# A change to a kernel

A Trainium2 kernel in raw Bass. Each change is traced through the code before it is run; then its result is given, and at the end why.

## The inputs

From the reference program:

~~~python
D_MODEL = 1024
BATCH = 1
SEQ = 512
DEPTH = 1
DEC_BATCH = 1
DEC_SEQ = 512
PAST_LEN = 128
HEAD_DIM = 64
MIX_WIDTH = D_MODEL
A_WIDTH = MIX_WIDTH // 2
B_WIDTH = MIX_WIDTH - A_WIDTH
A_HEADS = A_WIDTH // HEAD_DIM
A_KV_HEADS = A_HEADS // 4
A_GROUP = A_HEADS // A_KV_HEADS
B_HEADS = B_WIDTH // HEAD_DIM
Q_BLOCK = 128
GRID_W = 64
WIN_ROWS = 8
WIN_COLS = 16
ROPE_THETA = 10000.0
ROPE_AXIS_DIM = HEAD_DIM // 2
D_FF = 4 * D_MODEL
EPS = 1e-6
IN_COLS = A_WIDTH + 2 * A_KV_HEADS * HEAD_DIM + 3 * B_WIDTH
kernel_name = "hybrid_gqa_axialrope_natten_encoder"
_drawn_inputs = setup_inputs
def setup_inputs(seed: int = 0) -> dict:
    key = jax.random.key(seed)
    ks = jax.random.split(key, 16)
    f32 = jnp.float32
    def gain(k, shape):
        return (1.0 + 0.02 * jax.random.normal(k, shape)).astype(f32)
    def weight(k, shape, fan_in):
        return (jax.random.normal(k, shape) * fan_in ** -0.5).astype(f32)
    return {
        "x_prompt": jax.random.normal(ks[0], (BATCH, SEQ, D_MODEL), f32),
        "x_sample": jax.random.normal(ks[1], (DEC_BATCH, DEC_SEQ, D_MODEL), f32),
        "norm_attn_g": gain(ks[2], (DEPTH, D_MODEL)),
        "w_in": weight(ks[3], (DEPTH, D_MODEL, IN_COLS), D_MODEL),
        "q_norm_g": gain(ks[4], (DEPTH, HEAD_DIM)),
        "k_norm_g": gain(ks[5], (DEPTH, HEAD_DIM)),
        "nat_rel_bias": (0.1 * jax.random.normal(ks[6], (DEPTH, B_HEADS, 2 * WIN_ROWS - 1, 2 * WIN_COLS - 1))).astype(f32),
        "out_norm_a_g": gain(ks[7], (DEPTH, A_WIDTH)),
        "out_norm_b_g": gain(ks[8], (DEPTH, B_WIDTH)),
        "w_out": weight(ks[9], (DEPTH, MIX_WIDTH, D_MODEL), MIX_WIDTH),
        "norm_mlp_g": gain(ks[10], (DEPTH, D_MODEL)),
        "w_up": weight(ks[11], (DEPTH, D_MODEL, D_FF), D_MODEL),
        "w_down": weight(ks[12], (DEPTH, D_FF, D_MODEL), D_FF),
        "final_norm_g": gain(ks[13], (D_MODEL,)),
    }
def setup_inputs(seed=0):
    import zlib
    import numpy as np
    out = dict(_drawn_inputs(seed))
    spreads = {}
    factors = {'q_norm_g': 5.538,
     'k_norm_g': 4.674,
     'out_norm_a_g': 5.317,
     'out_norm_b_g': 5.513,
     'norm_mlp_g': 3.856,
     'final_norm_g': 2.729}
    for name, (base, spread) in spreads.items():
        noise = np.random.default_rng([zlib.crc32(name.encode()), seed]).standard_normal(out[name].shape)
        drawn = base * np.exp(spread * noise) if base else spread * noise
        out[name] = __import__('jax').numpy.asarray(drawn.astype(out[name].dtype))
    for name, factor in factors.items():
        out[name] = (out[name] * factor).astype(out[name].dtype)
    return out
~~~

## The kernel

This version passes the check below. Parts that the changes do not touch are left out, as marked.

~~~python
from contextlib import ExitStack
import numpy as np
import concourse.bass as bass
from concourse import mybir
F32 = mybir.dt.float32
F32R = mybir.dt.float32r
ALU = mybir.AluOpType
ACT = mybir.ActivationFunctionType
AX_X = mybir.AxisListType.X
P = 128
D = 1024
SEQ = 512
NB = 2
TOK = NB * SEQ
NT = TOK // P
TPB = NT // NB
DT = D // P
HD = 64
AH, KVH, BH = 8, 2, 8
# ... lines 20 to 22 left out
FF = 4 * D
EPS = 1e-6
# ... lines 25 to 34 left out
BROW, BLEN, BPAD = 2 * WC - 1, 480, 7
# ... lines 36 to 40 left out
PC = 512
RAW_SLOTS = 4
W_SLOTS = 4
FC = 512
NCHUNK = FF // FC
# ... lines 46 to 61 left out
BIG = 3.0e38
# ... lines 63 to 111 left out
PIECE_OUT = N_PJ * DT
PIECE_UP = PIECE_OUT + N_OUT * DT
PIECE_DOWN = PIECE_UP + NB * DT
S_CH = NCHUNK
VERS = 7
PER_UP, PER_DOWN = DT, 2 * VERS
PER_CHUNK = PER_UP + PER_DOWN
# ... lines 119 to 130 stand in the diff
    first, second = (s // 2) % 2, s // 4
    half, b = (first, second) if c == 0 else (second, first)
# ... lines 133 to 142 stand in the diff
        return n
    c, k = divmod(n - PIECE_DOWN + PER_UP, PER_CHUNK)
    return PIECE_DOWN + (c - 1) * PER_UP + k
# ... lines 146 to 156 stand in the diff
              (2, 0): [6, 7], (2, 1): [6, 7]}
FIRST_WAVE = TPB
HSUM_AT = 3 * DT + 4 + 1
# ... lines 160 to 182 left out
def encoder_program(nc, xs_in, w_in, bias_tab, w_gains, final_gain, qk_gains, w_out, w_up, w_down,
                    rope_c, mask_c, ident_c, ys_out):
    with ExitStack() as ctx:
        def sb(name, shape, dt=F32, where=ctx):
            return where.enter_context(nc.sbuf_tensor(name, shape, dt))
        def sem(name):
            return ctx.enter_context(nc.semaphore(name))
# ... lines 190 to 198 left out
        b22 = sb("b22", [P, 2, PC], F32, space)
# ... lines 200 to 202 left out
        stat = sb("stat", [P, 4, NT, 2])
        half_ms = sb("half_ms", [P, NT])
        rms = sb("rms", [P, 4, NT, 2])
        rstd = sb("rstd", [P, 4, NT, 2])
        eps = sb("eps", [P, 1])
# ... lines 208 to 218 left out
        sqf = sb("sqf", [P, 4, 2, SEQ], F32, space)
        t1 = sb("t1", [P, 2, PC], F32, space)
        b11 = sb("b11", [P, 2, PC], F32, space)
# ... lines 222 to 230 left out
        b12 = sb("b12", [P, 2, PC], F32, space)
# ... lines 232 to 244 left out
        out_gain = sb("out_gain", [P, D], F32, space)
# ... lines 246 to 248 left out
        uv_hi = sb("uv_hi", [P, 5, 2, SEQ], F32R, space)
        uv_lo = sb("uv_lo", [P, 5, 2, SEQ], F32R, space)
# ... lines 251 to 253 left out
        s3 = sb("s3", [P, 2, SEQ], F32, space)
# ... lines 255 to 268 left out
        xr = sb("xr", [P, NT, D])
# ... lines 270 to 281 left out
        yo = sb("yo", [P, NT, D], F32, space)
# ... lines 283 to 288 left out
        xg_ready = sem("xg_ready")
        half_ready = sem("half_ready")
# ... lines 291 to 302 left out
        gain_landed = sem("gain_landed")
# ... lines 304 to 311 left out
        lo_split = sem("lo_split")
# ... lines 313 to 316 left out
        sumsq = sem("sumsq")
        rms_ready = sem("rms_ready")
        rstd_ready = sem("rstd_ready")
# ... lines 320 to 346 left out
        b_landed = [sem(f"b_landed{n}") for n in range(4)]
        t_done = sem("t_done")
        up_full = sem("up_full")
        down_full = sem("down_full")
        relu_done = sem("relu_done")
        sq_done = sem("sq_done")
        s3_done = sem("s3_done")
        s12_done = sem("s12_done")
# ... lines 355 to 361 stand in the diff
        early_out = sem("early_out")
        late_out = sem("late_out")
        block = ctx.enter_context(nc.Block())
        def over(ap, axis, n):
            shape = list(ap.shape)
# ... lines 367 to 371 left out
        def w_piece(n):
            blk, d = BLOCKS[n // DT], n % DT
            dram = {"w_in": w_in, "w_out": w_out, "w_up": w_up}[blk.weight]
            return dram[d * P:(d + 1) * P, blk.col0:blk.col0 + blk.width], blk.width
        def free_slot(eng, n):
# ... lines 377 to 382 left out
            elif k >= PER_UP:
                eng.wait_ge(down_full, full_down(c, (k - PER_UP) // 2, 3))
            elif k % 4 == 3:
                eng.wait_ge(up_full, full_up(c, k // 4 * 4 + 3))
            else:
                eng.wait_ge(w_used, PIECE_DOWN + (c - 1) * (PER_UP - 2) + k - k // 4 + 1)
        def up_part(w, slot, kt):
            return w[:, slot, kt * UC:(kt + 1) * UC]
        def b_tile(v, kt):
            return (b11, (b21_0, b21_1), b11, t1, b12, b22, (b21_0, b21_1))[v][kt][:, :] if v in (1, 6) else (
                b11, None, b11, t1, b12, b22)[v][:, kt, :]
        def u_source(name, kt):
            if name == "S3":
                return s3[:, kt, :]
            return sqf[:, {"A11": 0, "S2": 0, "A12": 1, "S4": 1, "S1": 2, "A22": 3}[name], kt, :]
# ... lines 398 to 403 left out
            else:
                eng.wait_ge(w_used, last_piece + 1)
        ACT0, DVE0 = 20, 20
# ... lines 407 to 412 stand in the diff
        def stk_at(head):
            return stk0 if head % STK_SLOTS == 0 else stk12[:, head % STK_SLOTS - 1, :, :]
        def copy_slot(head):
            return max(PREPS[PREP_NO["Q", head // 2]][0] + 3, TPB * (head - HD_SLOTS) + A0 + LAG_S + TPB + 1)
        @block.sync
        def _(sp):
            def load_x(t, dst, landed):
                sp.dma_start(dst, tok_rows(xs_in[t // TPB], t)).then_inc(landed, 16)
            def load_piece(n, src, width):
                raw = raw_no(n)
                if raw >= RAW_SLOTS:
# ... lines 424 to 426 left out
                    sp.wait_ge(lo_split, before + 1)
# ... lines 428 to 436 left out
            sp.dma_start(w_gain[:, :, :].rearrange("p m d -> p (m d)"), w_gains).then_inc(gain_landed, 16)
# ... lines 438 to 482 left out
            sp.wait_ge(w_used, PIECE_OUT - DT)
# ... lines 484 to 487 left out
            sp.wait_ge(lo_split, PIECE_OUT)
# ... lines 489 to 516 left out
            def load_b(c, n):
                r0, c0 = c * FC + (n // 2) * UC, (n % 2) * PC
                for kt in range(2):
                    dst = (b11[:, kt, :], b12[:, kt, :], (b21_0, b21_1)[kt][:, :], b22[:, kt, :])[n]
                    sp.dma_start(dst, w_down[r0 + kt * P:r0 + (kt + 1) * P, c0:c0 + PC]).then_inc(b_landed[n], 16)
# ... lines 522 to 531 left out
            for c in range(1, S_CH):
                if c == 1:
                    sp.wait_ge(w_used, PIECE_DOWN)
                    sp.dma_start(out_gain[:, :], final_gain.to_broadcast([P, D])).then_inc(gain_landed, 16)
                for p in range(4):
                    load_up(c, p)
                sp.wait_ge(t_done, 8 * c)
                for n, v in ((0, 2), (1, 4), (3, 5), (2, 6)):
                    sp.wait_ge(lo_split, down_piece(c - 1, v, 1) + 1)
# ... lines 541 to 543 left out
            for t in range(NT):
                for late, ready in ((False, early_out), (True, late_out)):
                    sp.wait_ge(ready, t + 1)
                    cols = half_of(t, late)
                    sp.dma_start(tok_rows(ys_out[t // TPB], t)[:, :, cols], yo[:, t, cols]).then_inc(y_stored, 16)
            sp.wait_ge(y_stored, 16 * 2 * NT)
        def norm_no(m, t):
            return m * NT + t - (TPB if m else 0)
# ... lines 552 to 565 left out
        SQ0 = [0, NT, 3 * NT, 4 * NT]
# ... lines 567 to 574 left out
        def act_square(act, m, t):
# ... lines 576 to 579 left out
            for g, (src, c0, c1) in enumerate(parts):
                nc.scalar.activation(norm_dst(m, t, c0, c1), src, ACT.Square,
                                     accum_out=stat[:, m, t, g:g + 1]).then_inc(sumsq, 1)
            n = len(parts)
            act.wait_ge(sumsq, SQ0[m] + (t + 1) * n)
            nc.scalar.activation(rms[:, m, t, 0:n], stat[:, m, t, 0:n], ACT.Sqrt, bias=eps[:, 0:1],
                                 scale=1.0 / (c1 - c0)).then_inc(rms_ready, 1)
# ... lines 587 to 600 left out
        def dve_norm(dve, m, t):
# ... lines 602 to 604 left out
            dve.wait_ge(rms_ready, e + 1)
            nc.vector.reciprocal(rstd[:, m, t, 0:n], rms[:, m, t, 0:n]).then_inc(rstd_ready, 1)
            dve.wait_ge(rstd_ready, e + 1)
# ... lines 608 to 610 left out
        def dve_hT_lo(dve, m, t):
            for j in range(2):
                dve.wait_ge(hT_hi_ready, 2 * (m * NT + t) + j + 1)
                nc.vector.tensor_tensor(hT_part(1, t, j),
                                        norm_bank(m, t, j)[:, :].rearrange("p (d q) -> p d q", q=P),
                                        hT_part(0, t, j).bitcast(F32), ALU.subtract).then_inc(hT_lo_ready, 1)
        def pe_norm(pe, m, t):
            e = m * NT + t
            nbanks = len(NORM_BANKS[m, t // TPB])
            pe.wait_ge(xn_ready, norm_no(m, t) + 1)
# ... lines 621 to 648 left out
        def act_split(act, n, slot, width=PC, g=None):
            split_waits_raw(act, n)
            free_slot(act, n)
            if n == 0:
                act.wait_ge(gain_landed, 16)
# ... lines 654 to 659 left out
        def dve_split(dve, n, slot, width=PC, g=None):
# ... lines 661 to 666 left out
            ins.then_inc(lo_split, 1)
# ... lines 668 to 695 left out
        def _(pe):
# ... lines 697 to 727 left out
            def run_block(i, bank_wait, also=None):
# ... lines 729 to 731 left out
                for k in range(FIRST_WAVE if i == 0 else 0, DT - 2 if paired else DT):
                    n = i * DT + k
                    pe.wait_ge(lo_split, n + 1)
                    products(n % W_SLOTS, k, DT - 1, kind, (h_hi, h_lo), blk.banks, blk.seqs, bank_wait, blk.width)
# ... lines 736 to 739 left out
                if paired:
                    pe.wait_ge(lo_split, (i + 1) * DT)
# ... lines 742 to 754 left out
            for i in range(TPB):
# ... lines 756 to 758 left out
                for k in range(i + 1):
                    if k == i:
                        pe.wait_ge(lo_split, i + 1)
# ... lines 762 to 935 left out
            def up(c):
                for p in range(PER_UP):
                    n = up_piece(c, p)
                    pe.wait_ge(lo_split, n + 1)
                    for s in range(p // 4 * 4, p // 4 * 4 + 4):
                        if p % 4 == 0:
                            pe.wait_ge(c_added, bank_added(c - 1, s))
                        jj, b = s % 2, s % 4 // 2
                        cols = slice(jj * P, (jj + 1) * P)
                        for kt in range(2):
                            k = p % 4 * 2 + kt
                            mm = three(ps[s][:, :], up_part(w_hi, n % W_SLOTS, kt)[:, cols],
                                       up_part(w_lo, n % W_SLOTS, kt)[:, cols], h_hi(k, b, 0, SEQ), h_lo(k, b, 0, SEQ),
                                       k == 0, k == DT - 1)
                        if p % 4 == 3:
                            mm.then_inc(up_full, 1)
                        elif s % 4 == 3:
# ... lines 953 to 961 stand in the diff
                    for kt in range(2):
                        slot = down_piece(c, v, kt) % W_SLOTS
                        tok = slice(t * P, (t + 1) * P)
                        mm = three(ps[bank0 + t][:, :], uv_hi[:, U_SLOT[name], kt, tok], uv_lo[:, U_SLOT[name], kt, tok],
                                   w_hi[:, slot, :], w_lo[:, slot, :], first and kt == 0, last and kt == 1,
                                   not first)
                    mm.then_inc(down_full, 1)
            def down_products(c):
                def added(v):
                    return lambda t: pe.wait_ge(c_added, add_no(c, v, t) + 1)
                product(c, 0, 0, lambda t: pe.wait_ge(relu_done, 8 * c + t + 1), True, True)
# ... lines 973 to 980 stand in the diff
                    up(c)
                down_products(c)
        @block.scalar
        def _(act):
            square = lambda m, t: act_square(act, m, t)
            hT_hi_of = lambda m, t: act_hT_hi(act, m, t)
            def take(i):
                blk = BLOCKS[i]
                for pos, bank in enumerate(blk.banks):
# ... lines 990 to 996 left out
                    wait_bank(act, FULL_BEFORE[i], pos, len(blk.banks), DT * (i + 1) - 1)
# ... lines 998 to 1003 left out
            def down_high(c, v, kt):
                n = down_piece(c, v, kt)
                if v in (0, 1, 5):
                    act.wait_ge(b_landed[{0: 0, 1: 2, 5: 3}[v]], 32 * (c + 1))
                else:
                    act.wait_ge(t_done, 8 * c + {3: 0, 4: 2, 2: 4, 6: 6}[v] + kt + 1)
                free_slot(act, n)
                nc.scalar.copy(w_hi[:, n % W_SLOTS, :], b_tile(v, kt)).then_inc(hi_split, 1)
            def up_high(c, p):
                n = up_piece(c, p)
                split_waits_raw(act, n)
                free_slot(act, n)
                for kt in range(2):
                    k = p % 4 * 2 + kt
                    ins = nc.scalar.mul(up_part(w_hi, n % W_SLOTS, kt), up_part(w_raw, raw_no(n) % RAW_SLOTS, kt),
                                        w_gain[:, 2, k:k + 1])
                ins.then_inc(hi_split, 1)
            def squares(c, s0, s1):
# ... lines 1022 to 1029 stand in the diff
                        i = N_PJ + N_OUT + s // 4
                        wait_bank(act, FULL_BEFORE[i], s % 4, FT, DT * (i + 1) - 1)
                    nc.scalar.activation(sqf[:, blk, kt, :], ps[s][:, :], ACT.Relu).then_inc(relu_done, 1)
                    act.wait_ge(relu_done, 8 * c + s + 1)
                    nc.scalar.activation(sqf[:, blk, kt, :], sqf[:, blk, kt, :], ACT.Square).then_inc(sq_done, 1)
            def u_high(c, name):
                for kt in range(2):
                    if name in ("A11", "A12", "A22"):
                        act.wait_ge(sq_done, square_no(c, {"A11": 0, "A12": 1, "A22": 3}[name], kt) + 1)
                    elif name == "S3":
                        act.wait_ge(s3_done, 2 * c + kt + 1)
                    elif name == "S4":
                        act.wait_ge(s4_done, 2 * c + kt + 1)
                    else:
# ... lines 1044 to 1050 stand in the diff
            def final_square(t, late):
# ... lines 1052 to 1057 stand in the diff
                squares(c, 0, 4)
                u_high(c, "A11")
                up_high(c, 7)
                u_high(c, "S3")
                down_high(c, 0, 0)
                down_high(c, 0, 1)
                down_high(c, 1, 0)
                squares(c, 4, 8)
                u_high(c, "A12")
                down_high(c, 1, 1)
            def chunk_down(c):
                u_high(c, "S2")
                down_high(c, 2, 0)
                down_high(c, 2, 1)
                u_high(c, "S1")
                if c == 0:
                    u_high(c, "S3")
# ... lines 1075 to 1099 stand in the diff
                rows = (slice(0, HD), slice(HD, P))[part]
                bank = ps[prep_bank(n)]
                if what == "K":
# ... lines 1103 to 1107 left out
            def run_blocks(i0, i1, at_end):
                for i in range(i0, i1):
                    for k in range(DT):
                        n = i * DT + k + W_SLOTS
                        if i == 0:
                            woven(BLOCKS[i], k, square, hT_hi_of)
                        if k == DT - 1:
                            at_end(i)
# ... lines 1116 to 1122 stand in the diff
                            act.wait_ge(hstat, 2 * NT)
                            nc.scalar.activation(hss[:, :, :], hss[:, :, :], ACT.Sqrt, bias=eps[:, 0:1],
                                                 scale=1.0 / HD).then_inc(hrms_ready, 1)
                            nc.scalar.activation(half_ms[:, 0:1], eps[:, 0:1], ACT.Exp)
# ... lines 1127 to 1130 left out
            nc.scalar.activation(half_ms[:, 0:1], eps[:, 0:1], ACT.Sqrt)
# ... lines 1132 to 1146 left out
            def exp_b(n):
# ... lines 1148 to 1150 left out
                nc.scalar.activation(probB[:, n % PROB_SLOTS, :], sB[:, n % SB_SLOTS, :], ACT.Exp,
                                     bias=negmax[:, 1, n:n + 1], scale=-1.0).then_inc(pB_ready, 1)
# ... lines 1153 to 1157 left out
            def y_square(i):
# ... lines 1159 to 1162 left out
                nc.scalar.activation(sqj[:, i % TPB, :].rearrange("p (g c) -> p g c", c=2 * HD), y_part(t, j),
                                     ACT.Square, accum_out=stat[:, 1, t, j:j + 1]).then_inc(sumsq, 1)
# ... lines 1165 to 1169 left out
            for s in range(NSLOT + 1):
# ... lines 1171 to 1181 left out
                if s == Y_RMS:
                    act.wait_ge(sumsq, SQ0[1] + 2 * TPB)
                    nc.scalar.activation(rms[:, 1, 0:TPB, :], stat[:, 1, 0:TPB, :], ACT.Sqrt, bias=eps[:, 0:1],
                                         scale=2.0 / D).then_inc(yrms_ready, 1)
# ... lines 1186 to 1191 left out
            def up0_end(i):
                if i == N_PJ + N_OUT:
                    squares(0, 0, 4)
# ... lines 1195 to 1214 stand in the diff
                    nc.scalar.mul(yo[:, t - 1, cols], yo[:, t - 1, cols], rstd[:, 3, t - 1, 0:1]).then_inc(early_out, 1)
        @block.vector
        def _(dve):
            norm = lambda m, t: dve_norm(dve, m, t)
            hT_lo_of = lambda m, t: dve_hT_lo(dve, m, t)
            def take(i):
                blk = BLOCKS[i]
                for pos, bank in enumerate(blk.banks):
# ... lines 1223 to 1229 left out
                    wait_bank(dve, FULL_BEFORE[i], pos, len(blk.banks), DT * (i + 1) - 1)
# ... lines 1231 to 1237 left out
            def add_residual(full_before, pos, nbanks, last_piece, bank, t, half):
                wait_bank(dve, full_before, pos, nbanks, last_piece)
                nc.vector.tensor_tensor(xr[:, t, half * PC:(half + 1) * PC], ps[bank][:, :],
                                        xr[:, t, half * PC:(half + 1) * PC], ALU.add).then_inc(dve_evac, 1)
            def down_low(c, v, kt):
                n = down_piece(c, v, kt)
                dve.wait_ge(hi_split, n + 1)
                nc.vector.tensor_tensor(w_lo[:, n % W_SLOTS, :], b_tile(v, kt), w_hi[:, n % W_SLOTS, :].bitcast(F32),
                                        ALU.subtract).then_inc(lo_split, 1)
            def up_low(c, p):
                n = up_piece(c, p)
                dve.wait_ge(hi_split, n + 1)
                for kt in range(2):
                    k = p % 4 * 2 + kt
                    ins = nc.vector.scalar_tensor_tensor(up_part(w_lo, n % W_SLOTS, kt),
                                                         up_part(w_raw, raw_no(n) % RAW_SLOTS, kt), w_gain[:, 2, k:k + 1],
                                                         up_part(w_hi, n % W_SLOTS, kt).bitcast(F32), ALU.mult,
                                                         ALU.subtract)
                ins.then_inc(lo_split, 1)
            def u_low(c, name):
                for kt in range(2):
# ... lines 1259 to 1264 stand in the diff
                nc.vector.tensor_tensor(sqf[:, 2, kt, :], sqf[:, 2, kt, :], sqf[:, 3, kt, :], ALU.add).then_inc(s12_done, 1)
            def sum_s2(c, kt):
                dve.wait_ge(s12_done, 4 * c + kt + 1)
                dve.wait_ge(uv_hi_ready, high_no(c, "A11", kt) + 1)
                nc.vector.tensor_tensor(sqf[:, 0, kt, :], sqf[:, 2, kt, :], sqf[:, 0, kt, :],
                                        ALU.subtract).then_inc(s12_done, 1)
            def add_x(c, v, tiles=range(TPB)):
                b, half = ((0, 0), (0, 0), (0, 1), (1, 1), (1, 1), (0, 1), (1, 0))[v]
                for t in tiles:
                    dve.wait_ge(down_full, full_down(c, v, t))
                    if v in (1, 4):
# ... lines 1276 to 1307 stand in the diff
                sum_s1(c, 1)
                down_low(c, 1, 1)
            def chunk_down(c):
# ... lines 1311 to 1331 stand in the diff
                up_low(c + 1, 2)
                up_low(c + 1, 3)
            def head_sums(t):
# ... lines 1335 to 1339 left out
                nc.vector.tensor_tensor(rt[:, 0, :], qk, qk, ALU.mult).then_inc(hstat, 1)
                dve.wait_ge(hstat, 2 * t + 1)
                nc.vector.tensor_reduce(hss[:, t, :], rt[:, 0, :].rearrange("p (h d) -> p h d", d=HD), AX_X,
                                        ALU.add).then_inc(hstat, 1)
            def head_reciprocals():
                dve.wait_ge(hrms_ready, 1)
                nc.vector.reciprocal(hss[:, :, :], hss[:, :, :]).then_inc(hstat_ready, 1)
            def prep_low(n, part):
# ... lines 1348 to 1352 left out
                if what == "K":
                    ins = nc.vector.tensor_tensor(k_lo1[m][rows, part, :], bank[rows, :],
                                                  k_hh[m][rows, part, :].bitcast(F32), ALU.subtract)
                else:
                    slot = m % PAIR_SLOTS
                    ins = nc.vector.scalar_tensor_tensor(q_hl[other, slot, part, :], bank[rows, :], QSCALE,
                                                         q_hl[rows, slot, part, :].bitcast(F32), ALU.mult,
                                                         ALU.subtract)
                if part == 1:
                    ins.then_inc(prep_lo, 1)
            def run_blocks(i0, i1, at_end):
                for i in range(i0, i1):
                    for k in range(DT):
                        n = i * DT + k + W_SLOTS
                        if i == 0:
                            woven(BLOCKS[i], k, norm, hT_lo_of)
                        if k == DT - 1:
                            at_end(i)
# ... lines 1371 to 1377 stand in the diff
                            head_sums(2 * (n - HSUM_AT))
                            head_sums(2 * (n - HSUM_AT) + 1)
                        if n == HSUM_AT + NT // 2 + 1:
# ... lines 1381 to 1406 left out
            def bias_max(n):
# ... lines 1408 to 1413 left out
                nc.vector.tensor_tensor_reduce(
                    sB[:, n % SB_SLOTS, :], ps[B_BANK][:, 0:KW], biasm[:, B_VARIANT[q], h, :],
                    scale=-1.0, scalar=BIG, op0=ALU.add, op1=ALU.min,
                    accum_out=negmax[:, 1, n:n + 1]).then_inc(maxB_ready, 1)
            outs = [0]
            def head_out(g, head):
# ... lines 1420 to 1431 left out
                nc.vector.reciprocal(pinv[:, n, :], o[:, :, s0]).then_inc(inv_ready, 1)
                dve.wait_ge(inv_ready, n + 1)
                y0 = TQA + h * HD if g == "A" else c0 + v0
                nc.vector.tensor_tensor(pj[:, b * TPB:(b + 1) * TPB, y0:y0 + HD], o[:, :, v0:v0 + HD],
                                        over(pinv[:, n, :], 2, HD), ALU.mult).then_inc(
                                            yA_written if g == "A" else yB_written, 1)
            def y_low(i):
                t, j = i // 2, i % 2
                dve.wait_ge(hT_hi_ready, 2 * NT + i + 1)
                nc.vector.tensor_tensor(hT_part(1, t, j), ps[PREP_BANK][:, :].rearrange("p (d q) -> p d q", q=P),
                                        hT_part(0, t, j).bitcast(F32), ALU.subtract).then_inc(hT_lo_ready, 1)
            for s in range(NSLOT + 1):
# ... lines 1444 to 1456 left out
                if s == Y_RECIP:
                    dve.wait_ge(yrms_ready, 1)
                    nc.vector.reciprocal(rstd[:, 1, 0:TPB, :], rms[:, 1, 0:TPB, :]).then_inc(yrstd_ready, 1)
# ... lines 1460 to 1464 left out
            def out_end(i):
                o = i - N_PJ
                dve.wait_ge(xr_landed[o // 2], 16 * TPB)
                for pos, bank in enumerate(BLOCKS[i].banks):
                    add_residual(FULL_BEFORE[i], pos, 4, DT * (i + 1) - 1, bank, (o // 2) * TPB + pos, o % 2)
            run_blocks(N_PJ, N_PJ + N_OUT, out_end)
            def up0_end(i):
                if i == N_PJ + N_OUT:
# ... lines 1473 to 1478 stand in the diff
            for c in range(S_CH):
                if c:
                    chunk_up(c)
                chunk_down(c)
        @block.gpsimd
        def _(pool):
# ... lines 1485 to 1489 left out
            nc.gpsimd.memset(eps[:, :], EPS).then_inc(eps_ready, 1)
# ... lines 1491 to 1511 left out
            for t in range(NT):
# ... lines 1513 to 1532 left out
                nc.gpsimd.tensor_tensor(pj[:, t, 0:TKA].rearrange("p (h g d) -> p g h d", g=2, d=HD),
                                        rt[:, 1, 0:TKA].rearrange(pair, g=2, d=HD),
                                        rt[:, 2, 0:TKA].rearrange(pair, g=2, d=HD), ALU.add).then_inc(rope_done, 1)
            def stage(pair):
# ... lines 1537 to 1546 left out
                nc.gpsimd.tensor_tensor(stg[:, 1, :], q, stg[:, 0, :].bitcast(F32), ALU.subtract)
                nc.gpsimd.tensor_tensor(stg[:, 3, :], k, stg[:, 2, :].bitcast(F32),
                                        ALU.subtract).then_inc(stg_ready, 1)
                pool.wait_ge(stg_ready, pair + 1)
            stage(0)
            pool.wait_ge(w_used, PIECE_OUT - DT)
# ... lines 1553 to 1556 left out
                stage(pair)
            pool.wait_ge(yrstd_ready, 1)
            for t in range(TPB):
# ... lines 1560 to 1579 stand in the diff
                for kt in range(2):
                    pool.wait_ge(lo_split, down_piece(c, 1, kt) + 1)
# ... lines 1582 to 1625 stand in the diff
    nc = bacc.Bacc("TRN2", target_bir_lowering=False, num_devices=1)
    arrays = {}
    def dram(name, a):
# ... lines 1629 to 1631 left out
    x = [dram(n, np.asarray(inputs[n]).reshape(SEQ, D)) for n in ("x_prompt", "x_sample")]
    w = {n: dram(n, np.asarray(inputs[n])[0]) for n in ("w_in", "w_out", "w_up", "w_down")}
    bias = np.asarray(inputs["nat_rel_bias"])[0, :, ::-1, ::-1].reshape(BH, -1)
    bias = np.pad(bias, ((0, 0), (BPAD, BLEN - BPAD - bias.shape[1])))
    out_norm = np.concatenate([np.asarray(inputs["out_norm_a_g"])[0], np.asarray(inputs["out_norm_b_g"])[0]])
    w_gains = np.stack([np.asarray(inputs["norm_attn_g"])[0], out_norm, np.asarray(inputs["norm_mlp_g"])[0]])
    w_gains = np.ascontiguousarray(w_gains.reshape(3, DT, P).transpose(2, 0, 1)).reshape(P, 3 * DT)
# ... lines 1639 to 1650 left out
~~~

## The check

Each version is built for the chip and then run in the instruction-level simulator with its race detector on. The run must end, and the outputs must be finite and agree with the reference within bounds. A version can fail by a data race, a semaphore race, a deadlock, NaN or inf, wrong values, a read of memory that it has not written, or a refusal by the build. The simulator fills memory that was never written with NaN and refuses most reads of bytes that still belong to an earlier tile. The race detector takes semaphore waits and drains, with what follows from them, as order. Queue order serves between TensorE's matmuls and transposes, except in the row-tile case below; on another engine it does not order a compute instruction's write after an earlier compute instruction's read, whatever the distance. It also counts as data races, when nothing orders them, two engines on one PSUM bank and 32-partition quadrant, reads included; two matmuls from different row tiles of one tiling mode into one bank and quadrant; and two Pool instructions in which different Q7 cores both read or both write the same 16 partitions, the cores being counted from each operand's start partition. A wait on an engine's compute instruction covers its earlier compute instructions. Most reads of SBUF or PSUM bytes last written under another tensor's name are refused, padding included.

## Change 1, to the kernel above

~~~diff
--- before.py
+++ after.py
@@ -119,12 +119,8 @@
 UC = FC // 2
 U_SLOT = {"A11": 0, "A12": 1, "S2": 2, "S1": 3, "S3": 4, "S4": 0, "A22": 1}
 PRODUCTS = ["A11", "A12", "S2", "S1", "S3", "S4", "A22"]
-POOL_LOW = ("S4", "A22")
 def hi_order(c):
     return ("A11 A12 S2 S1 S3 S4 A22" if c == 0 else "A11 S3 A12 S2 S1 S4 A22").split()
-def low_no(c, name, kt):
-    names = POOL_LOW if name in POOL_LOW else [x for x in hi_order(c) if x not in POOL_LOW]
-    return 2 * len(names) * c + 2 * list(names).index(name) + kt
 def high_no(c, name, kt):
     return 2 * VERS * c + 2 * hi_order(c).index(name) + kt
 def block_of(c, s):
@@ -133,10 +129,13 @@
     return 2 * b + half, s % 2
 def square_no(c, blk, kt):
     return 8 * c + [block_of(c, s) for s in range(8)].index((blk, kt))
+LAST_ORDER = (0, 1, 2, 3, 5, 4, 6)
+def place(c, v):
+    return LAST_ORDER.index(v) if c == NCHUNK - 1 else v
 def up_piece(c, p):
     return PIECE_DOWN + c * PER_CHUNK - PER_UP + p
 def down_piece(c, v, kt):
-    return up_piece(c, PER_UP) + 2 * v + kt
+    return up_piece(c, PER_UP) + 2 * place(c, v) + kt
 DOWN_PIECES = {down_piece(c, v, kt) for c in range(S_CH) for v in range(VERS) for kt in range(2)}
 def raw_no(n):
     if n < PIECE_DOWN:
@@ -146,11 +145,11 @@
 def full_up(c, s):
     return 8 * (c - 1) + s + 1
 def add_no(c, v, t):
-    return TPB * (VERS * c + v) + t
+    return TPB * (VERS * c + place(c, v)) + t
 def bank_added(c, bank):
     return add_no(c, 6 if bank < 4 else 5, bank % 4) + 1
 def full_down(c, v, t):
-    return 4 * (VERS * c + v) + t + 1
+    return 4 * (VERS * c + place(c, v)) + t + 1
 FULL_BEFORE = [sum(len(x.banks) - 1 for x in BLOCKS[:i]) for i in range(len(BLOCKS) + 1)]
 FULL_DOWN = FULL_BEFORE[-1]
 NORM_BANKS = {(0, 0): [4, 5, 6, 7], (0, 1): [4, 5, 6, 7], (1, 0): [0, 1, 2, 3], (1, 1): [6, 7],
@@ -355,7 +354,6 @@
         s4_done = sem("s4_done")
         uv_hi_ready = sem("uv_hi_ready")
         uv_lo_ready = sem("uv_lo_ready")
-        uv_lo_pool = sem("uv_lo_pool")
         c_added = sem("c_added")
         u_hi_ready = sem("u_hi_ready")
         u_lo_ready = sem("u_lo_ready")
@@ -407,6 +405,8 @@
         DVE1 = DVE0 + 2 * NT
         def half_of(t, late):
             return slice(PC, D) if late == (t < TPB) else slice(0, PC)
+        def late_square_no(t):
+            return SQ0[3] + (TPB + t if t < TPB else TPB + t)
         def added_of(t, late):
             v = (5 if t < TPB else 6) if late else (1 if t < TPB else 4)
             return add_no(NCHUNK - 1, v, t % TPB) + 1
@@ -953,9 +953,8 @@
                             mm.then_inc(w_used, 1)
             def product(c, v, bank0, tile_wait, first, last):
                 name = PRODUCTS[v]
-                low = uv_lo_pool if name in POOL_LOW else uv_lo_ready
                 pe.wait_ge(uv_hi_ready, high_no(c, name, 1) + 1)
-                pe.wait_ge(low, low_no(c, name, 1) + 1)
+                pe.wait_ge(uv_lo_ready, high_no(c, name, 1) + 1)
                 pe.wait_ge(lo_split, down_piece(c, v, 1) + 1)
                 for t in range(TPB):
                     tile_wait(t)
@@ -973,8 +972,12 @@
                 product(c, 1, 4, lambda t: pe.wait_ge(relu_done, 8 * c + 4 + t + 1), True, True)
                 product(c, 2, 0, added(0), False, True)
                 product(c, 3, 4, added(1), True, True)
-                product(c, 4, 0, added(2), False, True)
-                product(c, 5, 4, added(3), False, True)
+                if c == NCHUNK - 1:
+                    product(c, 5, 4, added(3), False, True)
+                    product(c, 4, 0, added(2), False, True)
+                else:
+                    product(c, 4, 0, added(2), False, True)
+                    product(c, 5, 4, added(3), False, True)
                 product(c, 6, 0, added(4), False, True)
             for c in range(S_CH):
                 if c:
@@ -1022,8 +1025,7 @@
                 for s in range(s0, s1):
                     blk, kt = block_of(c, s)
                     if s == 0 and c:
-                        act.wait_ge(uv_lo_ready, 10 * c)
-                        act.wait_ge(uv_lo_pool, 4 * c)
+                        act.wait_ge(uv_lo_ready, 2 * VERS * c)
                     if c:
                         act.wait_ge(up_full, full_up(c, s))
                     else:
@@ -1044,7 +1046,7 @@
                         act.wait_ge(s12_done, 4 * c + (2 if name == "S2" else 0) + kt + 1)
                     if kt == 0:
                         v = {"S4": 0, "A22": 1, "S2": 2, "S1": 3, "S3": 4, "A11": 5, "A12": 6}[name]
-                        cv = c if name in POOL_LOW else c - 1
+                        cv = c if name in ("S4", "A22") else c - 1
                         if cv >= 0:
                             act.wait_ge(down_full, full_down(cv, v, 3))
                     nc.scalar.copy(uv_hi[:, U_SLOT[name], kt, :], u_source(name, kt)).then_inc(uv_hi_ready, 1)
@@ -1052,6 +1054,29 @@
                 act.wait_ge(c_added, added_of(t, late))
                 nc.scalar.activation(junk[:, t, int(late), :], xr[:, t, half_of(t, late)], ACT.Square,
                                      accum_out=stat[:, 3, t, int(late):int(late) + 1]).then_inc(sumsq, 1)
+            def final_root(t):
+                act.wait_ge(half_ready, t // TPB + 1)
+                act.wait_ge(sumsq, late_square_no(t) + 1)
+                nc.scalar.activation(rms[:, 3, t, 0:1], stat[:, 3, t, 1:2], ACT.Sqrt, bias=half_ms[:, t:t + 1],
+                                     scale=1.0 / D).then_inc(rms_ready, 1)
+            def last_down_high():
+                c = NCHUNK - 1
+                down_high(c, 5, 0)
+                down_high(c, 5, 1)
+                u_high(c, "A22")
+                for t in range(TPB):
+                    final_square(t, False)
+                nc.scalar.activation(rms[:, 3, 0, 1:2], eps[:, 0:1], ACT.Sqrt)
+                down_high(c, 4, 0)
+                down_high(c, 4, 1)
+                for t in range(TPB):
+                    if t == TPB - 1:
+                        down_high(c, 6, 0)
+                        down_high(c, 6, 1)
+                    final_square(t, True)
+                    final_root(t)
+                for t in range(TPB, NT):
+                    final_square(t, False)
             def chunk_up(c):
                 for p in range(4, 7):
                     up_high(c, p)
@@ -1075,25 +1100,17 @@
                 down_high(c, 3, 0)
                 down_high(c, 3, 1)
                 u_high(c, "S4")
+                if c == NCHUNK - 1:
+                    last_down_high()
+                    return
                 down_high(c, 4, 0)
                 down_high(c, 4, 1)
                 u_high(c, "A22")
-                if c == NCHUNK - 1:
-                    for t in range(TPB):
-                        final_square(t, False)
-                down_high(c, 5, 0)
-                down_high(c, 5, 1)
-                if c == NCHUNK - 1:
-                    for t in range(TPB, NT - 1):
-                        final_square(t, False)
-                down_high(c, 6, 0)
-                down_high(c, 6, 1)
-                if c == NCHUNK - 1:
-                    final_square(NT - 1, False)
-                    nc.scalar.activation(rms[:, 3, 0, 1:2], eps[:, 0:1], ACT.Sqrt)
-                else:
-                    for p in range(4):
-                        up_high(c + 1, p)
+                for v in (5, 6):
+                    down_high(c, v, 0)
+                    down_high(c, v, 1)
+                for p in range(4):
+                    up_high(c + 1, p)
             def prep_high(n, part):
                 what, m = PREPS[n][1]
                 act.wait_ge(prep_turned, n + 1)
@@ -1116,7 +1133,8 @@
                         if i:
                             woven(BLOCKS[i], k, square, hT_hi_of)
                         if n >= PIECE_DOWN:
-                            down_high(0, (n - PIECE_DOWN) // 2, n % 2)
+                            if k < DT - 1:
+                                down_high(0, (n - PIECE_DOWN) // 2, n % 2)
                         elif i != N_PJ - 1 or n < PIECE_OUT:
                             act_split(act, n, n % W_SLOTS, width_of(n), piece_gain(n))
                         if n == HSUM_AT + NT // 2:
@@ -1195,20 +1213,19 @@
                     u_high(0, "A11")
                     u_high(0, "A12")
                 else:
-                    squares(0, 4, 8)
+                    squares(0, 4, 6)
+                    down_high(0, 1, 1)
+                    squares(0, 6, 8)
             run_blocks(N_PJ + N_OUT, N_PJ + N_OUT + 2, up0_end)
             for c in range(S_CH):
                 if c:
                     chunk_up(c)
                 chunk_down(c)
-            for t in range(NT + 1):
+            for t in range(TPB, NT + 1):
                 if t < NT:
                     final_square(t, True)
-                    act.wait_ge(half_ready, t // TPB + 1)
-                    act.wait_ge(sumsq, SQ0[3] + NT + t + 1)
-                    nc.scalar.activation(rms[:, 3, t, 0:1], stat[:, 3, t, 1:2], ACT.Sqrt, bias=half_ms[:, t:t + 1],
-                                         scale=1.0 / D).then_inc(rms_ready, 1)
-                if t:
+                    final_root(t)
+                if t > TPB:
                     act.wait_ge(rstd_ready, norm_no(3, t))
                     act.wait_ge(xg_ready, t)
                     cols = half_of(t - 1, False)
@@ -1259,6 +1276,26 @@
                     dve.wait_ge(uv_hi_ready, high_no(c, name, kt) + 1)
                     nc.vector.tensor_tensor(uv_lo[:, U_SLOT[name], kt, :], u_source(name, kt),
                                             uv_hi[:, U_SLOT[name], kt, :].bitcast(F32), ALU.subtract).then_inc(uv_lo_ready, 1)
+            def sum_t(c):
+                for n in (0, 1, 3):
+                    dve.wait_ge(b_landed[n], 32 * (c + 1))
+                dve.wait_ge(lo_split, down_piece(c - 1, 3, 1) + 1)
+                for kt in range(2):
+                    nc.vector.tensor_tensor(t1[:, kt, :], b12[:, kt, :], b11[:, kt, :], ALU.subtract).then_inc(t_done, 1)
+                for kt in range(2):
+                    dve.wait_ge(t_done, 8 * c + kt + 1)
+                    nc.vector.tensor_tensor(b12[:, kt, :], b22[:, kt, :], b12[:, kt, :], ALU.subtract).then_inc(t_done, 1)
+            def sum_t2(c):
+                for kt in range(2):
+                    dve.wait_ge(lo_split, down_piece(c, 0, kt) + 1)
+                    dve.wait_ge(t_done, 8 * c + 2 + kt + 1)
+                    nc.vector.tensor_tensor(b11[:, kt, :], b12[:, kt, :], b11[:, kt, :], ALU.add).then_inc(t_done, 1)
+            def sum_s3(c):
+                for kt in range(2):
+                    dve.wait_ge(sq_done, max(square_no(c, 0, kt), square_no(c, 2, kt)) + 1)
+                    dve.wait_ge(down_full, full_down(c - 1, 4, 3))
+                    nc.vector.tensor_tensor(s3[:, kt, :], sqf[:, 0, kt, :], sqf[:, 2, kt, :],
+                                            ALU.subtract).then_inc(s3_done, 1)
             def sum_s1(c, kt):
                 dve.wait_ge(sq_done, max(square_no(c, 2, kt), square_no(c, 3, kt)) + 1)
                 dve.wait_ge(s3_done, 2 * c + kt + 1)
@@ -1276,32 +1313,54 @@
                         dve.wait_ge(c_added, add_no(c, v - 1, t) + 1)
                     dst = xr[:, b * TPB + t, half * PC:(half + 1) * PC]
                     nc.vector.tensor_tensor(dst, ps[v % 2 * 4 + t][:, :], dst, ALU.add).then_inc(c_added, 1)
-            def finish():
-                for t in range(NT + 1):
-                    if t in (0, TPB):
-                        dve.wait_ge(sumsq, SQ0[3] + t + TPB)
-                        nc.vector.tensor_scalar(half_ms[:, t:t + TPB], stat[:, 3, t:t + TPB, 0], 1.0 / D, EPS, ALU.mult,
-                                                ALU.add).then_inc(half_ready, 1)
-                    if t < NT:
-                        add_x(NCHUNK - 1, 5 + t // TPB, (t % TPB,))
+            def half_mean(b):
+                dve.wait_ge(sumsq, SQ0[3] + 2 * TPB * b + TPB)
+                tiles = slice(b * TPB, (b + 1) * TPB)
+                nc.vector.tensor_scalar(half_ms[:, tiles], stat[:, 3, tiles, 0], 1.0 / D, EPS, ALU.mult,
+                                        ALU.add).then_inc(half_ready, 1)
+            def finish(t):
+                dve.wait_ge(rms_ready, norm_no(3, t) + 1)
+                nc.vector.reciprocal(rstd[:, 3, t, 0:1], rms[:, 3, t, 0:1]).then_inc(rstd_ready, 1)
+                dve.wait_ge(rstd_ready, norm_no(3, t) + 1)
+                dve.wait_ge(c_added, added_of(t, True))
+                cols = half_of(t, True)
+                nc.vector.scalar_tensor_tensor(yo[:, t, cols], xr[:, t, cols], rstd[:, 3, t, 0:1], out_gain[:, cols],
+                                               ALU.mult, ALU.mult).then_inc(late_out, 1)
+            def last_down_low():
+                c = NCHUNK - 1
+                down_low(c, 5, 0)
+                down_low(c, 5, 1)
+                u_low(c, "A22")
+                add_x(c, 3)
+                down_low(c, 4, 0)
+                down_low(c, 4, 1)
+                half_mean(0)
+                dve.wait_ge(gain_landed, 32)
+                for t in range(TPB):
+                    add_x(c, 5, (t,))
                     if t:
-                        dve.wait_ge(rms_ready, norm_no(3, t))
-                        nc.vector.reciprocal(rstd[:, 3, t - 1, 0:1], rms[:, 3, t - 1, 0:1]).then_inc(rstd_ready, 1)
-                        dve.wait_ge(rstd_ready, norm_no(3, t))
-                        if t == 1:
-                            dve.wait_ge(gain_landed, 32)
-                        dve.wait_ge(c_added, added_of(t - 1, True))
-                        cols = half_of(t - 1, True)
-                        nc.vector.scalar_tensor_tensor(yo[:, t - 1, cols], xr[:, t - 1, cols], rstd[:, 3, t - 1, 0:1],
-                                                       out_gain[:, cols], ALU.mult, ALU.mult).then_inc(late_out, 1)
+                        finish(t - 1)
+                down_low(c, 6, 0)
+                down_low(c, 6, 1)
+                finish(TPB - 1)
+                add_x(c, 4)
+                half_mean(1)
+                for t in range(TPB):
+                    add_x(c, 6, (t,))
+                    if t:
+                        finish(TPB + t - 1)
+                finish(NT - 1)
             def chunk_up(c):
                 for p in range(4, 7):
                     up_low(c, p)
                 u_low(c, "A11")
                 up_low(c, 7)
+                sum_s3(c)
                 u_low(c, "S3")
                 down_low(c, 0, 0)
                 down_low(c, 0, 1)
+                sum_t(c)
+                sum_t2(c)
                 down_low(c, 1, 0)
                 sum_s1(c, 0)
                 u_low(c, "A12")
@@ -1311,21 +1370,30 @@
                 sum_s2(c, 0)
                 sum_s2(c, 1)
                 u_low(c, "S2")
-                add_x(c, 0)
                 down_low(c, 2, 0)
                 down_low(c, 2, 1)
+                add_x(c, 0)
+                u_low(c, "S1")
+                down_low(c, 3, 0)
+                down_low(c, 3, 1)
                 add_x(c, 1)
-                u_low(c, "S1")
                 if c == 0:
                     u_low(c, "S3")
-                for v in (3, 4, 5, 6):
-                    down_low(c, v, 0)
-                    down_low(c, v, 1)
-                    if c < NCHUNK - 1 or v < 6:
-                        add_x(c, v - 1)
+                add_x(c, 2)
+                u_low(c, "S4")
                 if c == NCHUNK - 1:
-                    finish()
+                    last_down_low()
                     return
+                down_low(c, 4, 0)
+                down_low(c, 4, 1)
+                add_x(c, 3)
+                down_low(c, 5, 0)
+                down_low(c, 5, 1)
+                u_low(c, "A22")
+                add_x(c, 4)
+                down_low(c, 6, 0)
+                down_low(c, 6, 1)
+                add_x(c, 5)
                 up_low(c + 1, 0)
                 up_low(c + 1, 1)
                 add_x(c, 6)
@@ -1371,7 +1439,8 @@
                         if i:
                             woven(BLOCKS[i], k, norm, hT_lo_of)
                         if n >= PIECE_DOWN:
-                            down_low(0, (n - PIECE_DOWN) // 2, n % 2)
+                            if k < DT - 1:
+                                down_low(0, (n - PIECE_DOWN) // 2, n % 2)
                         elif i != N_PJ - 1 or n < PIECE_OUT:
                             dve_split(dve, n, n % W_SLOTS, width_of(n), piece_gain(n))
                         if HSUM_AT <= n < HSUM_AT + NT // 2:
@@ -1473,6 +1542,7 @@
                     u_low(0, "A11")
                     u_low(0, "A12")
                 else:
+                    down_low(0, 1, 1)
                     sum_s1(0, 0)
                     sum_s1(0, 1)
             run_blocks(N_PJ + N_OUT, N_PJ + N_OUT + 2, up0_end)
@@ -1560,20 +1630,18 @@
                 for j in range(2):
                     nc.gpsimd.tensor_scalar(y_part(t, j), y_part(t, j), rstd[:, 1, t, j:j + 1], None,
                                             ALU.mult).then_inc(y_scaled, 1)
-            def sum_t(c):
+            def sum_t():
                 for n in (0, 1, 3):
-                    pool.wait_ge(b_landed[n], 32 * (c + 1))
-                if c:
-                    pool.wait_ge(lo_split, down_piece(c - 1, 3, 1) + 1)
+                    pool.wait_ge(b_landed[n], 32)
                 for kt in range(2):
                     nc.gpsimd.tensor_tensor(t1[:, kt, :], b12[:, kt, :], b11[:, kt, :], ALU.subtract).then_inc(t_done, 1)
                 for kt in range(2):
-                    pool.wait_ge(t_done, 8 * c + kt + 1)
+                    pool.wait_ge(t_done, kt + 1)
                     nc.gpsimd.tensor_tensor(b12[:, kt, :], b22[:, kt, :], b12[:, kt, :], ALU.subtract).then_inc(t_done, 1)
-            def sum_t2(c):
+            def sum_t2():
                 for kt in range(2):
-                    pool.wait_ge(lo_split, down_piece(c, 0, kt) + 1)
-                    pool.wait_ge(t_done, 8 * c + 2 + kt + 1)
+                    pool.wait_ge(lo_split, down_piece(0, 0, kt) + 1)
+                    pool.wait_ge(t_done, 2 + kt + 1)
                     nc.gpsimd.tensor_tensor(b11[:, kt, :], b12[:, kt, :], b11[:, kt, :], ALU.add).then_inc(t_done, 1)
             def sum_t4(c):
                 pool.wait_ge(b_landed[2], 32 * (c + 1))
@@ -1582,44 +1650,40 @@
                     pool.wait_ge(t_done, 8 * c + 4 + kt + 1)
                     b21 = (b21_0, b21_1)[kt]
                     nc.gpsimd.tensor_tensor(b21[:, :], b21[:, :], b11[:, kt, :], ALU.subtract).then_inc(t_done, 1)
-            def sum_s3(c):
+            def sum_s3():
                 for kt in range(2):
-                    pool.wait_ge(sq_done, max(square_no(c, 0, kt), square_no(c, 2, kt)) + 1)
-                    if c:
-                        pool.wait_ge(down_full, full_down(c - 1, 4, 3))
+                    pool.wait_ge(sq_done, max(square_no(0, 0, kt), square_no(0, 2, kt)) + 1)
                     nc.gpsimd.tensor_tensor(s3[:, kt, :], sqf[:, 0, kt, :], sqf[:, 2, kt, :],
                                             ALU.subtract).then_inc(s3_done, 1)
             def sum_s4(c):
                 for kt in range(2):
                     pool.wait_ge(s12_done, 4 * c + 2 + kt + 1)
-                    pool.wait_ge(uv_lo_ready, low_no(c, "A12", kt) + 1)
+                    pool.wait_ge(uv_lo_ready, high_no(c, "A12", kt) + 1)
                     nc.gpsimd.tensor_tensor(sqf[:, 1, kt, :], sqf[:, 1, kt, :], sqf[:, 0, kt, :],
                                             ALU.subtract).then_inc(s4_done, 1)
-            def u_low(c, name):
-                for kt in range(2):
-                    pool.wait_ge(uv_hi_ready, high_no(c, name, kt) + 1)
-                    nc.gpsimd.tensor_tensor(uv_lo[:, U_SLOT[name], kt, :], u_source(name, kt),
-                                            uv_hi[:, U_SLOT[name], kt, :].bitcast(F32), ALU.subtract).then_inc(uv_lo_pool, 1)
+            sum_t()
+            sum_t2()
+            sum_s3()
             for c in range(S_CH):
-                sum_t(c)
-                if c:
-                    sum_s3(c)
-                sum_t2(c)
-                if c == 0:
-                    sum_s3(c)
-                pool.wait_ge(uv_lo_ready, low_no(c, "S2", 1) + 1)
+                pool.wait_ge(lo_split, down_piece(c, 2, 1) + 1)
                 sum_s4(c)
-                pool.wait_ge(lo_split, down_piece(c, 2, 1) + 1)
-                u_low(c, "S4")
                 pool.wait_ge(lo_split, down_piece(c, 3, 1) + 1)
                 sum_t4(c)
-                pool.wait_ge(lo_split, down_piece(c, 4, 1) + 1)
-                u_low(c, "A22")
-            pool.wait_ge(gain_landed, 32)
-            for t in range(NT):
+            def gain_early(t):
                 pool.wait_ge(c_added, added_of(t, False))
                 cols = half_of(t, False)
                 nc.gpsimd.tensor_tensor(yo[:, t, cols], xr[:, t, cols], out_gain[:, cols], ALU.mult).then_inc(xg_ready, 1)
+            pool.wait_ge(gain_landed, 32)
+            for t in range(TPB):
+                gain_early(t)
+            for t in range(TPB):
+                pool.wait_ge(xg_ready, t + 1)
+                pool.wait_ge(rstd_ready, norm_no(3, t) + 1)
+                cols = half_of(t, False)
+                nc.gpsimd.tensor_scalar(yo[:, t, cols], yo[:, t, cols], rstd[:, 3, t, 0:1], None,
+                                        ALU.mult).then_inc(early_out, 1)
+            for t in range(TPB, NT):
+                gain_early(t)
 def kernel(**inputs):
     import concourse.bacc as bacc
     from concourse.bass_utils import run_bass_kernel_spmd
~~~

### Trace

1. The hunks in order.
 - `POOL_LOW` and `low_no` go; all low parts count on `uv_lo_ready`. `LAST_ORDER`/`place` put v=5 before v=4 in chunk 7 for `down_piece`, `add_no` and `full_down`.
 - Semaphore `uv_lo_pool` goes. `late_square_no` is new.
 - PE: products 5 and 4 swap in chunk 7.
 - ACT: `squares` waits `2 * VERS * c`; `final_root` and `last_down_high` are new; chunk 0's piece (1, 1) moves into `up0_end`; the tail loop starts at `TPB`.
 - DVE: takes `sum_t`, `sum_t2` and `sum_s3` for c>0, plus `u_low` of S4 and A22; `finish` is split into `half_mean`, `finish(t)` and `last_down_low`.
 - Pool: keeps chunk 0's sums, `sum_s4` and `sum_t4`; scales the early halves of tiles 0..3 and increments `early_out`.

2. Does the single `uv_lo_ready` count follow `hi_order`? For c>0 DVE runs A11, S3 (`chunk_up`), A12, S2, S1, S4, A22; for c=0 A11, A12, S2, S1, S3, S4, A22. Both equal `hi_order(c)`, so `high_no` indexes them and 14 per chunk matches `2 * VERS * c`. Pool's `sum_s4` dropped its wait for S2's low part, which must finish before `sqf` changes; `lo_split` of piece (c, 2, 1) comes after `u_low(c, "S2")` on DVE and covers it.

3. Do `t_done` increments from two engines mix? In chunk c>0 DVE makes 8c+1..8c+6 and Pool makes 8c+7 and 8c+8 after `pool.wait_ge(lo_split, down_piece(c, 3, 1) + 1)`, a piece that DVE splits behind `sum_t2(c)`. The next chunk's first DVE increment follows `down_low(c, 6, 1)`, which needs ACT's `down_high` for v=6, which waited `t_done` 8c+8. The DVE writes of `b12` wait for the reads through `t_done` 8c+1 and 8c+2, and those of `b11` through `lo_split` of (c, 0, kt). These stay ordered.

4. Chunk 0: in the last up block k=4..7 stand for down pieces (0,0),(0,1),(1,0),(1,1). `k < DT - 1` skips the last, and `up0_end` supplies it once on ACT (between squares 5 and 6) and once on DVE (before `sum_s1`). Piece order and `hi_split`/`lo_split` numbers are unchanged, and `sum_s1` still has its `s3_done` from Pool.

5. Chunk 7 positions: v=5 takes place 4 and v=4 takes place 5. A piece at place 6 reuses a slot of place 4; the printed branch of `free_slot` calls `full_down(c, (k - PER_UP) // 2, 3)`, which for 4 gives place(7, 4)=5, one product later than needed. The lines that derive c and k are left out. Does that over-wait hang? ACT's `down_high(c, 6, 0)` comes at t=3 after both v=4 pieces, and PE's product 4 needs only those, S3 and `added(2)`, so it completes.
 `add_x(c, 5)` now precedes `add_x(c, 4)`, yet reads `xr` columns written by `add_x(c, 2)`, with no own wait. It waits for product 5's `down_full`, and PE waited `added(3)` first, which covers v=2 on DVE. That closes.

6. Is there a cycle between `last_down_high` and `last_down_low`? `half_mean(0)` needs early squares 0..3, which need `c_added` of v=1 only. `final_root(0)` needs `half_ready` 1, and `final_square(0, True)` needs `add_x(c, 5, (0,))`; DVE reaches both without ACT's later work. `finish(0)` follows `add_x(c, 5, (1,))` and needs root 0. `half_mean(1)` needs early squares 4..7, which wait for `add_x(c, 4)` just before it. No hang appears.

7. Is `early_out` a semaphore race, with Pool (1..4) and ACT (5..8)? ACT's first increment waits `xg_ready` 5, made by `gain_early(4)`, after Pool's four scalings in Pool's queue. A wait on an engine's compute instruction covers its earlier compute instructions, so the order holds. Pool's scaling waits `xg_ready` and `rstd_ready` first, and its operands are SBUF.

8. The `sumsq` numbering of the final norm. `SQ0[3] = 4 * NT = 32`. ACT now issues:
 - `final_square(0..3, False)`: counts 33..36;
 - `final_square(0..3, True)`: 37..40;
 - `final_square(4..7, False)`: 41..44;
 - `final_square(4..7, True)`: 45..48.
 `half_mean` agrees: `SQ0[3] + 2 * TPB * b + TPB` is 36 for b=0 and 44 for b=1.
 `late_square_no(t)` is `SQ0[3] + (TPB + t if t < TPB else TPB + t)`. Both arms are the same. At t=0: 36, wait 37, right. At t=3: 39, wait 40, right. At t=4: 40, so `act.wait_ge(sumsq, late_square_no(t) + 1)` waits 41, whereas that tile's late square makes 45. At t=7 it waits 44 against 48.

9. Can another wait order it? In the tail loop ACT issues `final_square(4, True)`, writing `stat[:, 3, 4, 1:2]` by `accum_out`, then `final_root(4)`, which reads `stat[:, 3, t, 1:2]`. The other wait in `final_root` is `half_ready` 2, from `half_mean(1)`, which covers only `sumsq` 44, the early squares. No wait stands for count 45. The following loop waits, `rstd_ready` and `xg_ready`, come after the root.
 For t=5, `sumsq` 42 and `half_ready` 2 again cover nothing of count 46; tiles 6 and 7 are the same. The Trainium skill's VectorE page reports that a ScalarE accumulator output used by the next operation without a semaphore is read stale, although it measured it as the `scale` operand. Queue order on ACT therefore does not make the accumulated value visible. The removed formula, `SQ0[3] + NT + t + 1`, held exactly this order for all-early-first issue.

10. Weighing. The unordered pair is an ACT accumulator write and an ACT read of the same four bytes per partition, present for t=4..7 on every schedule. No other place examined hangs or is refused, and the data race would be reported before the output comparison. Stale or unwritten `stat` values are the consequence behind it. The forecast is a data race on `stat[:, 3, 4, 1]` in the last norm.

Verdict before the run: it fails with a data race (chance of passing: 4 in 100).

### Result

The version failed with a data race.

~~~text
RaceCondition: Single-core race (core 0)
READ(stat) without proper synchronization with prior op WRITE(stat) which is Activation instruction #922, but this READ is only synchronized with Activation instructions through #921.
Prior Instruction I-9628 : ACT Activation wait:S[c_added]>=221 out=[dt.float32@junk_set+4608:[[8192, 128], [1, 512]], dt.float32@stat_set+57:[[64, 128], [1, 1]]] in=[dt.float32@xr_set+4096:[[8192, 128], [1, 512]], 0, 1, 0] func=ActivationFunctionType.Square  update:S[sumsq]++1
Current Instruction I-9631 : ACT Activation wait:S[sumsq]>=41 out=[dt.float32@rms_set+56:[[64, 128], [1, 1]]] in=[dt.float32@stat_set+57:[[64, 128], [1, 1]], dt.float32@half_ms_set+4:[[8, 128], [1, 1]], 0.0009765625, 0] func=ActivationFunctionType.Sqrt  update:S[rms_ready]++1
~~~

## Trying a fix

Steps 8 and 9 found it: I-9628 is `final_square(4, True)`, write of `stat_set+57` and `sumsq` count 45, and I-9631 is `final_root(4)`, waiting only 41. A repair can make the second arm of `late_square_no` `NT + t`, giving waits of 45..48. `half_mean` and `norm_no` show no like slip.

~~~diff
--- before.py
+++ after.py
@@ -407,5 +407,5 @@
             return slice(PC, D) if late == (t < TPB) else slice(0, PC)
         def late_square_no(t):
-            return SQ0[3] + (TPB + t if t < TPB else TPB + t)
+            return SQ0[3] + (TPB + t if t < TPB else NT + t)
         def added_of(t, late):
             v = (5 if t < TPB else 6) if late else (1 if t < TPB else 4)
~~~

For t=4..7 the wait becomes 45..48, the exact counts of the late squares, each issued just before its root, so it cannot hang. Tiles 0..3 keep 37..40. No allocation or other count changes. The remaining risk is a fault hidden behind this one in the tail: the earlier writes of `yo`, whose placement is left out, or the `early_out` hand-over from Pool to ACT. The printed waits appear to order both, so a pass is likely. Chance of passing: 91 in 100.

The patched version passed the check.

The pass confirms that `NT + t` orders the roots of tiles 4 to 7 after their late squares, and that neither risk named in the forecast shows up in the simulator; the patched version was not run on a chip. The patch cures the fault and gives up no part of the change. The wait could also be mended in `final_root`, with the count worked out there.

## Why change 1 failed

The deciding rule is the check's: without a wait, queue order on ACT does not order this read after the accumulator write. Before the change all early squares came first, so `SQ0[3] + NT + t + 1` reached each late square's own count. On trn2 the Trainium skill's VectorE page reports a stale read when a ScalarE accumulator output is the next operation's `scale`. Here it is the input; a stale read on a chip is possible, but it was not run.

The trace in hindsight. Steps 8 and 9 decided it, and they hold.

One reason is false. Step 2 says S2's low part "must finish before `sqf` changes"; `sum_s4` writes `sqf[:, 1, kt, :]`, while S2's source is `sqf[:, 0, kt, :]`, and A12's low part, the reader of slot 1, is awaited.

Step 5 rested partly on left-out lines of `free_slot`. The patched version keeps everything of the change but one arm of `late_square_no`, so the doubts on hangs, on `t_done` and on `early_out` close in the simulator. The failing run reported tile 4 only; that tiles 5 to 7 had the same fault follows from the arithmetic.

To carry over. When a change reorders the instructions that increment a counting semaphore, list the new issue order with its running counts, and compute every wait formula for the first tile of each group, here tile 4 as well as tile 0.
